# A change to a kernel

A Trainium2 kernel in raw Bass for eight cores. Each change is traced through the code before it is run; then its result is given, and at the end why.

## The inputs

From the reference program:

~~~python
D_MODEL = 1024
BATCH = 8
SEQ = 2048
DEPTH = 2
DEC_BATCH = 128
DEC_SEQ = 1
PAST_LEN = 16384
PAGE_SIZE = 128
N_MIXERS = 2
N_LAYERS_A = (DEPTH + 1) // 2
N_LAYERS_B = DEPTH // 2
D_FF = 2816
CONV_A_WIDTH = 31
CONV_B_WIDTH = 3
RMS_EPS = 1e-6
LN_EPS = 1e-5
FFN_RES_WEIGHT = 0.5
kernel_name = "hybrid_conformer_shortconv_decoder_step"
def setup_inputs(seed: int = 0) -> dict:
    key = jax.random.key(seed)
    ks = iter(jax.random.split(key, 32))
    f32 = jnp.float32
    D = D_MODEL
    def nrm(shape, scale):
        return jax.random.normal(next(ks), shape, f32) * scale
    def gain(shape):
        return 1.0 + 0.02 * jax.random.normal(next(ks), shape, f32)
    return {
        "x_prompt": nrm((BATCH, SEQ, D), 1.0),
        "x_sample": nrm((DEC_BATCH, DEC_SEQ, D), 1.0),
        "state_conv_a": nrm((N_LAYERS_A, DEC_BATCH, CONV_A_WIDTH - 1, D), 1.0),
        "state_conv_b": nrm((N_LAYERS_B, DEC_BATCH, CONV_B_WIDTH - 1, D), 1.0),
        "ffn1_norm": gain((DEPTH, D)),
        "ffn1_w_gate": nrm((DEPTH, D, D_FF), D ** -0.5),
        "ffn1_w_up": nrm((DEPTH, D, D_FF), D ** -0.5),
        "ffn1_w_down": nrm((DEPTH, D_FF, D), D_FF ** -0.5),
        "mix_norm": gain((DEPTH, D)),
        "ffn2_norm": gain((DEPTH, D)),
        "ffn2_w_gate": nrm((DEPTH, D, D_FF), D ** -0.5),
        "ffn2_w_up": nrm((DEPTH, D, D_FF), D ** -0.5),
        "ffn2_w_down": nrm((DEPTH, D_FF, D), D_FF ** -0.5),
        "final_norm": gain((D,)),
        "a_w_pw1": nrm((N_LAYERS_A, D, 2 * D), D ** -0.5),
        "a_b_pw1": nrm((N_LAYERS_A, 2 * D), 0.02),
        "a_w_dw": nrm((N_LAYERS_A, CONV_A_WIDTH, D), CONV_A_WIDTH ** -0.5),
        "a_b_dw": nrm((N_LAYERS_A, D), 0.02),
        "a_ln_g": gain((N_LAYERS_A, D)),
        "a_ln_b": nrm((N_LAYERS_A, D), 0.02),
        "a_w_pw2": nrm((N_LAYERS_A, D, D), D ** -0.5),
        "a_b_pw2": nrm((N_LAYERS_A, D), 0.02),
        "b_w_in": nrm((N_LAYERS_B, D, 3 * D), D ** -0.5),
        "b_w_conv": nrm((N_LAYERS_B, CONV_B_WIDTH, D), CONV_B_WIDTH ** -0.5),
        "b_w_out": nrm((N_LAYERS_B, D, D), D ** -0.5),
    }
~~~

## The kernel

This version passes the check below. Parts that the changes do not touch are left out, as marked.

~~~python
import collections
import contextlib
import numpy as np
import concourse.bass as bass
import concourse.mybir as mybir
from concourse.bass_utils import run_bass_kernel_spmd
F32 = mybir.dt.float32
BF16 = mybir.dt.bfloat16
U8 = mybir.dt.uint8
I16 = mybir.dt.int16
U32 = mybir.dt.uint32
AF = mybir.ActivationFunctionType
# ... lines 13 to 15 left out
D = 1024
DFF = 2816
SEQ = 2048
NSAMP = 16
TT = SEQ + NSAMP
KC = 8
CA_W = 31
CB_W = 3
TILES = [(0, 412), (412, 412), (824, 412), (1236, 412), (1648, 416)]
NT = len(TILES)
# ... lines 26 to 28 left out
FFN_GROUPS = [(0, 6), (6, 8), (14, 8)]
# ... lines 30 to 45 left out
NCONST = 416
PH = 4
# ... lines 48 to 55 left out
NSLOT = 6
SLOT_ELEMS = 2048
HB_W = 2080
O_X = 0
O_XN = O_X + KC * TT * 4
O_HB = O_XN + KC * TT * 2
O_WR = O_HB + KC * HB_W * 2
O_CONST = O_WR + NSLOT * SLOT_ELEMS * 2
O_WQP = O_CONST + NCONST * 4
O_MASK = O_WQP + NG * NTAP * 4
O_ONES = O_MASK + 64
O_ST = O_ONES + 256
O_RS = O_ST + 4096
# ... lines 69 to 78 left out
O_CSB = O_TS + 128
O_QS = O_CSB + 512
O_U = O_S
O_T = O_U + 16384
O_SB = O_T + 8192
# ... lines 84 to 91 stand in the diff
NORMAL_ORDER = [(jj, ti) for jj in range(2) for ti in range(NT)]
FIRST_ORDER = [(0, 0), (0, 1), (1, 0), (1, 1), (0, 2), (1, 2), (0, 3), (1, 3), (0, 4), (1, 4)]
FFN_NORM = [0, 2, 3, 5]
FFN_FIRST_UPDATE = [0, 4, 7, 11]
# ... lines 96 to 98 left out
NORM_GAIN = [C_FFN1N[0], C_MIXN[0], C_FFN2N[0], C_FFN1N[1], C_MIXN[1], C_FFN2N[1], C_FINN]
# ... lines 100 to 103 left out
    def __init__(self, by, name, step=1):
        self.by = by
        self.name = name
        self.step = step
        self.value = {}
        self.place = {}
# ... lines 110 to 113 left out
    def up(self, *key):
        self.total += self.step
        self.clock[self.by] = self.clock.get(self.by, 0) + self.step
        assert self.value.setdefault(key, self.total) == self.total, (self.name, key)
        self.place[key] = self.clock[self.by]
        return self.handle, self.step
    def at(self, *key):
        return self, self.value.get(key, self.step), self.place.get(key, self.step)
# ... lines 122 to 124 left out
    def new(self, *marks):
        out = []
        for mark in marks:
            if mark is None:
                continue
            sig, value, place = mark
            if self.covered.get(sig.by, 0) < place:
                self.covered[sig.by] = place
                out.append((sig.handle, value))
        return out
    def must(self, mark):
        sig, value, place = mark
        self.covered[sig.by] = max(self.covered.get(sig.by, 0), place)
        return sig.handle, value
def weight_units():
    def ffn(f):
        for j0, n in FFN_GROUPS:
# ... lines 142 to 150 left out
    for mp in range(4):
# ... lines 152 to 155 left out
        for kind in "chb":
            yield "bin", kind, cp
    for mp in range(4):
        yield "bout", mp
    yield from ffn(3)
UNITS = list(weight_units())
class Order:
# ... lines 163 to 170 stand in the diff
    def use_banks(self, n):
        self.banks = collections.deque(range(n))
    def bank(self):
        b = self.banks.popleft()
        self.banks.append(b)
        return b
# ... lines 177 to 184 left out
    def queue_norm(self, n, ti, rest=0):
        self.later.append((n, ti, -1))
        for _ in range(rest):
# ... lines 188 to 221 left out
        bank = self.stat()
# ... lines 223 to 239 left out
    def pair_done(self, f, j, last):
        yield "refill", (f, "gate", j - j % 2), last
        yield "refill", (f, "up", j - j % 2), last
    def first_group(self):
# ... lines 244 to 257 left out
        for i, (j, ti) in enumerate(order):
# ... lines 259 to 264 left out
            if i in squares:
                tt, c0 = squares[i]
                for c in range(c0, c0 + 4):
                    yield "square", 0, tt, c
            yield from self.pump(8 if i == 15 else 4)
            if i in sums:
# ... lines 271 to 276 stand in the diff
            for m in range(KC):
                yield (kind,) + key + (m, ti, self.bank())
# ... lines 279 to 283 left out
                elif 0 < ti < NT - 1 and m == 2:
                    self.queue_norm(nxt, ti - 1, 2)
# ... lines 286 to 376 stand in the diff
                yield from self.tiled_final_stage("down", FFN_FIRST_UPDATE[f] + gi, (f, gi))
                for mp in range(4):
                    yield "refill", (f, "down", j0, mp), ("down", f, gi, KC - 1, NT - 1)
# ... lines 380 to 388 left out
        elif c in (5, 7):
            yield "z_mean", i0 + (4 if c == 5 else 6)
        elif c in (6, 8):
# ... lines 392 to 395 left out
        elif c in (3, 4, 6, 8):
# ... lines 397 to 418 left out
        update = None
# ... lines 420 to 472 left out
        for ti in range(1, NT):
# ... lines 474 to 491 left out
        for mp in range(4):
# ... lines 493 to 499 left out
        for ti in range(NT):
# ... lines 501 to 528 left out
        for mp in range(4):
# ... lines 530 to 534 left out
    for step in Order().whole():
# ... lines 536 to 540 left out
SLOT, FOLLOWS = ring_slots()
# ... lines 542 to 547 left out
def emit(nc, signals):
    def din(name, shape):
        return nc.dram_tensor(name, list(shape), F32, kind="ExternalInput").ap()
    def dout(name, shape):
        return nc.dram_tensor(name, list(shape), F32, kind="ExternalOutput").ap()
# ... lines 553 to 568 left out
    nap = dout("nap", [D, 30])
    nas = dout("nas", [D, NSAMP * 30])
    nbp = dout("nbp", [D, 2])
    nbs = dout("nbs", [D, NSAMP * 2])
# ... lines 573 to 580 left out
    psum = es.enter_context(nc.psum_tensor("ps", [128, 8, 512], F32))
    def view(off, shape, dt):
        isz = 4 if dt in (F32, U32) else 2
        n = int(np.prod(shape))
        v = arena[:, off:off + n * isz].bitcast(dt)
        if len(shape) == 2:
            return v.rearrange("p (a b) -> p a b", a=shape[0])
        if len(shape) == 3:
            return v.rearrange("p (a b c) -> p a b c", a=shape[0], b=shape[1])
        return v
    X = view(O_X, [KC, TT], F32)
    XN = view(O_XN, [KC, TT], BF16)
    HB = view(O_HB, [KC, HB_W], BF16)
# ... lines 594 to 596 left out
    ST = view(O_ST, [2, 512], F32)
# ... lines 598 to 604 stand in the diff
    ACCB3 = view(O_RS + 3072, [512], BF16)
    ACCB = view(O_ACCB, [512], BF16)
# ... lines 607 to 637 left out
    CBB = XN[:, 0:4, 1536:2048]
    CQ = XN[:, 4:8, 1536:2048]
    MV = view(O_SQ + 4096, [2, 512], F32)
# ... lines 641 to 655 stand in the diff
    def signal(by, name, step=1):
        sig = signals.setdefault(name, Signal(by, name, step))
        sig.bind(es.enter_context(nc.semaphore(name)), clock)
        return sig
# ... lines 660 to 665 left out
    unit_in = [landing("unit_in%d" % s) for s in range(NSLOT)]
# ... lines 667 to 670 left out
    nas_out = landing("nas_out")
    states_out = landing("states_out")
# ... lines 673 to 675 left out
    produced = signal("pe", "produced")
    sevened = signal("pe", "sevened")
    downed = signal("pe", "downed")
    norm_summed = signal("pe", "norm_summed")
# ... lines 680 to 689 left out
    logged = signal("act", "logged")
# ... lines 691 to 696 stand in the diff
    mean_squared = signal("act", "mean_squared")
# ... lines 698 to 700 left out
    tap2_done = signal("act", "tap2_done")
# ... lines 702 to 709 stand in the diff
    taps_cast = signal("dve", "taps_cast")
# ... lines 711 to 724 left out
    weight_summed = signal("pool", "weight_summed")
# ... lines 726 to 728 left out
    def slot_view(u):
        rows = dict(FFN_GROUPS)[u[2]] if len(u) == 4 else KC
        return WR[:, SLOT[u], 0:rows * 256].rearrange("p (a b) -> p a b", a=rows)
# ... lines 732 to 746 left out
        r0, rows = u[2], dict(FFN_GROUPS)[u[2]]
# ... lines 748 to 750 left out
    def x_before(upd, m, ti):
        return updated.at(upd - 1, m, ti) if upd > 0 else x_piece(ti, m)
    def x_of_norm(n, ti, c):
        for upd, after in NORM_AFTER_UPDATE.items():
# ... lines 755 to 758 left out
        t0, w = TILES[ti]
# ... lines 760 to 797 left out
    def tensor(e):
        waits = Waits()
        new, must = waits.new, waits.must
        freed = {}
        def group(b, w, terms, done, onto=False):
            for k, (lhs, rhs, marks) in enumerate(terms):
                early = new(*marks)
                for x in early[:-1]:
                    e.wait_ge(*x)
                mm = e.matmul(psum[:, b, 0:w], lhs, rhs, start=(k == 0 and not onto), stop=(k == len(terms) - 1),
                              skip_group_check=onto)
                for x in early[-1:]:
                    mm._wait_ge(*x)
            if done is not None:
                mm.then_inc(*done)
# ... lines 813 to 817 left out
        def unit_mark(unit, half=1):
            if unit in UNITS[0:2] and half == 0:
                return half_in[UNITS.index(unit)].at(0)
            return unit_in[SLOT[unit]].at(unit)
        for x in new(ones_set.at(0)):
            e.wait_ge(*x)
        for what, *a in Order().whole():
# ... lines 825 to 849 left out
            elif what == "products":
                f, j, ti, bg, bu = a
                w = TILES[ti][1]
                ug, uu = (f, "gate", j - j % 2), (f, "up", j - j % 2)
                group(bg, w, xn_terms(ug, j % 2, FFN_NORM[f], ti, [unit_mark(ug, j % 2), freed.get(bg)]), None)
                group(bu, w, xn_terms(uu, j % 2, FFN_NORM[f], ti, [unit_mark(uu, j % 2), freed.get(bu)]), produced.up(f, j, ti))
# ... lines 856 to 897 stand in the diff
                j0, n = FFN_GROUPS[gi]
                ud = (f, "down", j0, m // 2)
                wv = slot_view(ud)
                first = [freed.get(b), gated.at(f, j0 + n - 2, ti), gated.at(f, j0 + n - 1, ti), unit_mark(ud)]
# ... lines 902 to 999 left out
    def scalar(e):
        waits = Waits()
        new, must = waits.new, waits.must
# ... lines 1003 to 1011 left out
        for what, *a in Order().whole():
# ... lines 1013 to 1077 left out
            elif what == "norm_apply":
# ... lines 1079 to 1084 left out
                if split_norm(n, ti) and c == KC - 1:
# ... lines 1086 to 1088 left out
                    e.dma_start(out=ydst[:, c - 1:c + 1, t0:t0 + w], in_=X[:, c - 1:c + 1, t0:t0 + w]).then_inc(*stored.up("y", ti, c))
            elif what == "gate":
                f, j, ti, bg, bu, s = a
                w = TILES[ti][1]
                for x in new(st_freed[s]):
                    e.wait_ge(*x)
                e.activation(out=ST[:, s, 0:w], in_=psum[:, bg, 0:w], func=AF.Silu)._wait_ge(
# ... lines 1096 to 1116 stand in the diff
            elif what == "pw1":
                c, ti, ba, bg, s = a
# ... lines 1119 to 1121 left out
                e.activation(out=ST[:, s, 0:w], in_=psum[:, bg, 0:w], func=AF.Sigmoid, bias=ccol(C_BPW1 + 8 + c), scale=1.0)._wait_ge(
# ... lines 1123 to 1200 left out
    def vector(e):
        waits = Waits()
        new, must = waits.new, waits.must
# ... lines 1204 to 1206 left out
        for what, *a in Order().whole():
            if what == "in_squares":
                squares_read = in_summed.at(a[0])
            elif what == "norm_apply":
# ... lines 1211 to 1217 left out
                if split_norm(n, ti):
                    both = psum[:, bank[0]:bank[1] + 1:bank[1] - bank[0], 0:w // 2]
                    of_x = X[:, c, t0:t0 + w].rearrange("p (h t) -> p h t", h=2)
                    for h0, h1 in ((0, 1), (1, 2)) if c == 2 else ((0, 2),):
                        done = e.scalar_tensor_tensor(out=of_x[:, h0:h1, :], in0=of_x[:, h0:h1, :], scalar=ccol(NORM_GAIN[n] + c),
                                                      in1=both[:, h0:h1, :], op0=ALU.mult, op1=ALU.mult)._wait_ge(
                            *must(rooted.at("rms", n, ti, h1 - 1)))
                    done.then_inc(*applied.up(n, ti, c))
                    continue
                e.scalar_tensor_tensor(out=dst[:, c, t0:t0 + w], in0=X[:, c, t0:t0 + w], scalar=ccol(NORM_GAIN[n] + c),
                                       in1=root_of(n, ti, bank), op0=ALU.mult, op1=ALU.mult)._wait_ge(
                    *must(rooted.at("rms", n, ti))).then_inc(*applied.up(n, ti, c))
            elif what == "gate":
                f, j, ti, bg, bu, s = a
                t0, w = TILES[ti]
# ... lines 1233 to 1283 stand in the diff
                    *must(silued.at(f, j + m, ti))).then_inc(*gated.up(f, j + m, ti))
            elif what == "down":
                f, gi, m, ti, b = a
                t0, w = TILES[ti]
                upd = FFN_FIRST_UPDATE[f] + gi
                for x in new(x_before(upd, m, ti)):
                    e.wait_ge(*x)
                if split_norm(NORM_AFTER_UPDATE.get(upd), ti) and m == KC - 1:
                    for h, cols in enumerate(halves(ti)):
                        xh = X[:, m, t0 + cols.start:t0 + cols.stop]
                        e.scalar_tensor_tensor(out=xh, in0=psum[:, b, cols], scalar=0.5, in1=xh, op0=ALU.mult, op1=ALU.add)._wait_ge(
# ... lines 1295 to 1430 left out
            elif what == "bout":
# ... lines 1432 to 1435 left out
                e.tensor_tensor(out=X[:, m, t0:t0 + w], in0=psum[:, b, 0:w], in1=X[:, m, t0:t0 + w], op=ALU.add)._wait_ge(
                    *must(bouted.at(m, ti))).then_inc(*updated.up(BOUT_UPDATE, m, ti))
    def gpsimd(e):
        waits = Waits()
        new, must = waits.new, waits.must
        tile_added = None
# ... lines 1442 to 1448 stand in the diff
            e.wait_ge(*x)
        for half in range(2):
            if half:
                load_x(e, 1)
            for v in range(2):
                c0 = half * 128
                e.dma_start(out=slot_view(UNITS[v])[:, :, c0:c0 + 128], in_=unit_source(UNITS[v])[:, :, c0:c0 + 128]).then_inc(
                    *(unit_in[v].up(UNITS[v]) if half else half_in[v].up(0)))
        for ti in range(2, NT):
# ... lines 1458 to 1460 left out
        for what, *a in Order().whole():
# ... lines 1462 to 1484 left out
            elif what == "norm_apply":
                n, ti, c, bank = a
                if on_pool(n, ti, c):
# ... lines 1488 to 1490 left out
                    e.tensor_tensor(out=X[:, c, t0:t0 + w], in0=X[:, c, t0:t0 + w], in1=pool_root(ti),
                                    op=ALU.mult).then_inc(*pool_applied.up(n, ti, c))
# ... lines 1493 to 1495 left out
            elif what == "refill":
                unit, last = a
                if unit in FOLLOWS:
                    for x in new(behind[last[0]].at(*last[1:])):
# ... lines 1500 to 1531 stand in the diff
                for x in new(evicted.at(i), ln_read[r]):
# ... lines 1533 to 1535 left out
                e.tensor_tensor(out=CQ[:, r, :], in0=cslot(i), in1=cslot(i), op=ALU.mult).then_inc(*ln_squared.up(i))
# ... lines 1537 to 1544 left out
        new = waits.new
# ... lines 1546 to 1707 left out
~~~

## The check

Each version is built for the chip and then run in the instruction-level simulator with its race detector on. The run must end, and the outputs must be finite and agree with the reference within bounds. A version can fail by a data race, a semaphore race, a deadlock, NaN or inf, wrong values, a read of memory that it has not written, or a refusal by the build. The simulator fills memory that was never written with NaN and refuses most reads of bytes that still belong to an earlier tile.

## Change 1, to the kernel above

~~~diff
--- before.py
+++ after.py
@@ -84,8 +84,8 @@
 NPAIR = 2
 TW = TILES[0][1]
 O_TSUM = O_S
-O_WSUM = O_TSUM + NPAIR * 3 * 4 * TW * 2
-O_ACCB = max(O_SB + 4096, O_QS + 512, O_WSUM + 12 * 1024)
+O_WSUM = O_TSUM + NPAIR * 4 * 4 * TW * 2
+O_ACCB = max(O_SB + 4096, O_QS + 512, O_WSUM + 4 * 1024)
 ARENA = O_ACCB + 1024
 X_PIECES = [4, 2, 2, 1, 1]
 SUM_AT = 3
@@ -163,8 +163,10 @@
     def __init__(self):
         self.use_banks(6)
         self.next_stat = 0
-        self.next_set = 0
-        self.sum_set = {}
+        self.sums_ahead = collections.deque()
+        self.sum_place = {}
+        self.made = set()
+        self.aside = collections.deque()
         self.next_st = 0
         self.later = collections.deque()
         self.sum_bank = {}
@@ -271,6 +273,9 @@
                 self.queue_norm(0, sums[i])
             if (j, ti) in ((1, 4), (3, 4), (5, 4)):
                 yield from self.pair_done(0, j, ("products", 0, j, ti))
+                yield from self.next_sums()
+        self.h_sums(0, 0, 0)
+        self.h_sums(0, 0, 1)
     def tiled_final_stage(self, kind, upd, key):
         nxt = NORM_AFTER_UPDATE[upd]
         for ti in range(NT):
@@ -286,91 +291,158 @@
                 elif ti == NT - 1 and m == 1:
                     self.queue_norm(nxt, ti - 1, 1)
         self.queue_norm(nxt, NT - 1)
-    def weight_sums(self, f, j):
-        self.sum_set[f, j] = self.next_set
-        self.next_set ^= 1
-        yield "weight_sums", f, j, self.sum_set[f, j]
-    def seven_products(self, f, j, p):
+    def plain_pair(self, f, j):
+        return j < (6 if f == 0 else 2)
+    def start_sums(self, f):
+        assert not self.sums_ahead
+        self.nsum = 0
+        for gi, (j0, n) in enumerate(FFN_GROUPS):
+            for j in range(j0, j0 + n, 2):
+                if not self.plain_pair(f, j):
+                    self.sums_ahead.extend([(f, "gate", j), (f, "up", j)])
+            if gi < len(FFN_GROUPS) - 1:
+                self.sums_ahead.extend((f, "down", j0, mp) for mp in range(4))
+    def next_sums(self):
+        if self.sums_ahead:
+            unit = self.sums_ahead.popleft()
+            self.sum_place[unit] = self.nsum % 3
+            self.nsum += 1
+            yield "weight_sums", unit, self.sum_place[unit], self.nsum == 3
+    def x_sums(self, f, gi, p, which):
+        for i in which:
+            self.aside.append(("x_sum", f, gi, p, i))
+    def h_sums(self, f, gi, p):
+        for i in (3, 1, 2, 4):
+            self.aside.append(("h_sum", f, gi, p, i))
+    def spare(self, n):
+        for _ in range(n):
+            if self.aside:
+                self.made.add(self.aside[0])
+                yield self.aside.popleft()
+    def seven(self, i, unit, banks, gi, p):
+        f = unit[0]
+        if i in (1, 5, 6, 7, 4):
+            kind = "h_sum" if unit[1] == "down" else "x_sum"
+            for need in {5: [1], 6: [2], 7: [3], 4: [4]}.get(i, []):
+                assert (kind, f, 0 if kind == "x_sum" and need in (1, 3) else gi, p, need) in self.made
+        yield "seven", i, unit, banks, gi, p, self.sum_place[unit]
+    def seven_products(self, f, j, p, release=False):
+        gi = sum(j >= j0 for j0, _ in FFN_GROUPS) - 1
         ga, gb, ua, ub, gc, uc = [self.banks.popleft() for _ in range(6)]
         self.banks.extend((gb, ub, ga, gc, ua, uc))
-        g = "gate", (ga, gb, gc)
-        u = "up", (ua, ub, uc)
-        key = f, j, p, self.sum_set[f, j]
-        yield ("seven", 1) + g + key
-        yield ("first_copy",) + g + key
-        yield ("seven", 2) + g + key
-        yield ("sum11",) + g + key
-        yield ("seven", 1) + u + key
-        yield ("first_copy",) + u + key
-        yield ("seven", 2) + u + key
-        yield ("sum11",) + u + key
+        g = "gate", (ga, gb, gc), f, j, p
+        u = "up", (ua, ub, uc), f, j, p
+        ug = (f, "gate", j), (ga, gb, gc), gi, p
+        uu = (f, "up", j), (ua, ub, uc), gi, p
+        key = f, j, p
+        yield from self.seven(1, *ug)
+        yield ("first_copy",) + g
+        yield from self.seven(2, *ug)
+        yield ("sum11",) + g
+        yield from self.seven(1, *uu)
+        yield ("first_copy",) + u
+        yield from self.seven(2, *uu)
+        yield ("sum11",) + u
         yield ("quarter", 0, 0, gb, ub, 0) + key
-        yield ("seven", 6) + g + key
-        yield ("second_copy",) + g + key
-        yield ("seven", 5) + g + key
-        yield ("seven", 6) + u + key
-        yield ("second_copy",) + u + key
-        yield ("seven", 7) + g + key
-        yield ("third_copy",) + g + key
-        yield ("sum22",) + g + key
-        yield ("seven", 5) + u + key
-        yield ("seven", 7) + u + key
-        yield ("third_copy",) + u + key
-        yield ("sum22",) + u + key
+        yield from self.spare(1)
+        yield from self.seven(6, *ug)
+        yield ("second_copy",) + g
+        yield from self.seven(5, *ug)
+        yield from self.seven(6, *uu)
+        yield ("second_copy",) + u
+        yield from self.seven(7, *ug)
+        yield ("third_copy",) + g
+        yield ("sum22",) + g
+        yield from self.seven(5, *uu)
+        yield from self.seven(7, *uu)
+        yield ("third_copy",) + u
+        yield ("sum22",) + u
         yield ("quarter", 1, 1, gb, ub, 1) + key
-        yield ("seven", 4) + g + key
+        yield from self.spare(1)
+        yield from self.seven(4, *ug)
         yield ("quarter_silu", 1, 0, ga, ua, 0) + key
-        yield ("seven", 3) + g + key
-        yield ("sum12",) + g + key
+        yield from self.seven(3, *ug)
+        yield ("sum12",) + g
         yield ("quarter_silu", 0, 1, gc, uc, 1) + key
-        yield ("seven", 4) + u + key
+        if release:
+            yield from self.next_sums()
+        yield from self.seven(4, *uu)
         yield ("quarter_gate", 1, 0, ga, ua, 0) + key
-        yield ("seven", 3) + u + key
-        yield ("sum12",) + u + key
+        yield from self.seven(3, *uu)
+        yield ("sum12",) + u
         yield ("quarter_gate", 0, 1, gc, uc, 1) + key
+        yield from self.spare(1)
+        if release:
+            yield from self.next_sums()
+    def seven_downs(self, f, gi, mp):
+        a0, b0, a1, b1, c0, c1 = [self.banks.popleft() for _ in range(6)]
+        self.banks.extend((b0, b1, c0, a0, c1, a1))
+        banks = (a0, b0, c0), (a1, b1, c1)
+        unit = f, "down", FFN_GROUPS[gi][0], mp
+        last = gi, mp, banks
+        for i, p, after in ((1, 0, "clone"), (1, 1, "clone"), (5, 0, "22c"), (2, 0, "11"), (6, 0, "12a"), (5, 1, "22c"), (2, 1, "11"),
+                            (6, 1, "12a"), (7, 0, "22a"), (3, 0, "12c"), (7, 1, "22a"), (4, 0, "21"), (3, 1, "12c"), (4, 1, "21")):
+            yield from self.seven(i, unit, banks[p], gi, p)
+            yield "down_clone" if after == "clone" else "down_add", unit, gi, mp, p, banks[p], after
+            if mp == 3:
+                if i == 6:
+                    self.x_sums(f, gi + 1, p, (2,))
+                if i == 4:
+                    self.x_sums(f, gi + 1, p, (4,))
+            if (i, p) in ((6, 1), (3, 0), (4, 0), (4, 1)):
+                yield from self.spare(1)
     def ffn(self, f, hold=3):
         rate = 4 if f == 1 else 2
+        self.start_sums(f)
         for gi, (j0, n) in enumerate(FFN_GROUPS):
+            last = gi == len(FFN_GROUPS) - 1
             if f == 0 and gi == 0:
                 yield from self.first_group()
             for j in range(j0, j0 + n, 2):
                 if f == 0 and gi == 0:
                     continue
-                if j + 2 < j0 + n:
-                    yield from self.weight_sums(f, j + 2)
                 if j == 0:
+                    yield from self.next_sums()
+                    yield from self.next_sums()
                     for it, (jj, ti) in enumerate(FIRST_ORDER):
                         item = yield from self.products(f, jj, ti)
                         yield from self.gate(item)
                         yield from self.pump(rate if it < hold else max(rate, 3), hold=it < hold)
-                        if 4 <= it < 8:
-                            yield "column_sum", f, 0, it - 4
+                        if it == 3:
+                            self.x_sums(f, 0, 0, (3, 1, 2, 4))
+                        yield from self.spare(1)
                     yield from self.pair_done(f, j + 1, ("products", f, j + 1, NT - 1))
+                    yield from self.next_sums()
+                    self.x_sums(f, 0, 1, (3, 1, 2, 4))
                     continue
                 yield from self.seven_products(f, j, 0)
                 if j > 2:
-                    yield from self.seven_products(f, j, 1)
+                    if not last and j + 2 == j0 + n:
+                        self.h_sums(f, gi, 0)
+                    yield from self.seven_products(f, j, 1, release=True)
+                    if not last and j + 2 == j0 + n:
+                        self.h_sums(f, gi, 1)
                 for jj in range(2):
                     item = yield from self.products(f, j + jj, NT - 1)
                     yield from self.gate(item)
-                    if j == 2:
-                        yield "column_sum", f, 1, 2 * jj
-                        yield "column_sum", f, 1, 2 * jj + 1
+                    yield from self.spare(3)
                 if j == 2:
-                    yield from self.seven_products(f, j, 1)
-                    yield from self.pair_done(f, j, ("seven", f, j, 1, "up", 3))
+                    yield from self.seven_products(f, j, 1, release=True)
+                    yield from self.pair_done(f, j, ("seven", (f, "up", j), 1, 3))
                 else:
                     yield from self.pair_done(f, j, ("products", f, j + 1, NT - 1))
-            if gi < len(FFN_GROUPS) - 1:
-                for m in range(KC):
-                    if m == 4:
-                        yield from self.weight_sums(f, j0 + n)
-                    for ti in range(NT):
-                        yield "down", f, gi, m, ti, self.bank()
-                    if f == 0 and gi == 0:
-                        yield "column_sum", 0, m // 4, m % 4
-                    if m % 2 == 1:
-                        yield "refill", (f, "down", j0, m // 2), ("down", f, gi, m, NT - 1)
+            if not last:
+                yield from self.spare(8)
+                for mp in range(4):
+                    yield from self.seven_downs(f, gi, mp)
+                    for m in (2 * mp, 2 * mp + 1):
+                        yield "down", f, gi, m, NT - 1, self.bank()
+                        yield from self.spare(1)
+                        if f == 0 and gi == 0 and m < 4:
+                            self.x_sums(0, 0, m // 2, ((3, 1)[m % 2],))
+                    yield from self.next_sums()
+                    yield "refill", (f, "down", j0, mp), ("down", f, gi, 2 * mp + 1, NT - 1)
+                yield from self.spare(8)
             else:
                 if f == 0:
                     yield ("taps_load",)
@@ -598,7 +670,7 @@
     RS = view(O_RS, [2, 512], F32)
     SQ = view(O_SQ, [KC, 512], BF16)
     SQF = view(O_SQ, [4, 512], F32)
-    TSUM = view(O_TSUM, [NPAIR * 3 * 4, TW], BF16)
+    TSUM = view(O_TSUM, [NPAIR * 4 * 4, TW], BF16)
     SQA = view(O_HB + 4 * HB_W * 2, [7, 512], F32)
     SQ0 = view(O_CB, [8, 512], F32)
     ACCB0 = view(O_HB + 4 * HB_W * 2 + 14336, [512], BF16)
@@ -641,15 +713,21 @@
     ID32 = CONST[:, C_ID32:C_ID32 + 32]
     WDW = CONST[:, C_WDW:C_WDW + KC * CA_W].rearrange("p (c k) -> p c k", c=KC)
     WCB = CONST[:, C_WCB:C_WCB + KC * CB_W].rearrange("p (c k) -> p c k", c=KC)
-    def weight_sum(s, kind, i):
-        n = s * 8 + (0 if kind == "gate" else 4) + i
-        return view(O_WQP + n * 1024 if n < 4 else O_WSUM + (n - 4) * 1024, [4, 128], BF16)
-    def column_sum(p, i):
+    def weight_sum(place, i, rows=4):
+        off = (O_WQP, O_WSUM, O_RS)[place] + i * 1024
+        return view(off, [rows, 128], BF16)
+    def pair_of_tiles(p):
+        return [slice(TILES[ti][0], TILES[ti][0] + TW) for ti in (2 * p, 2 * p + 1)]
+    def x_sum(p, i):
         if i == 1:
-            t0, w = TILES[2 * p + 1]
-            return XN[:, 0:4, t0:t0 + w]
-        n = (p * 3 + {2: 0, 3: 1, 4: 2}[i]) * 4
+            return XN[:, 0:4, pair_of_tiles(p)[1]]
+        n = (p * 4 + {3: 0, 2: 1, 4: 2}[i]) * 4
         return TSUM[:, n:n + 4, :]
+    def h_sum(p, i, rows):
+        if i == 1:
+            return HB[:, 0:rows, pair_of_tiles(p)[1]]
+        n = (p * 4 + {2: 1, 4: 2, 3: 3}[i]) * 4
+        return TSUM[:, n:n + rows, :]
     def ccol(c0, n=1):
         return CONST[:, c0:c0 + n]
     clock = {}
@@ -691,6 +769,7 @@
     rooted = signal("act", "rooted")
     silued = signal("act", "silued")
     copied = signal("act", "copied")
+    cloned = signal("act", "cloned")
     sigmoided = signal("act", "sigmoided")
     state_shifted = signal("act", "state_shifted")
     evicted = signal("act", "evicted")
@@ -702,8 +781,10 @@
     ones_set = signal("dve", "ones_set")
     applied = signal("dve", "applied")
     gated = signal("dve", "gated")
-    column_summed = signal("dve", "column_summed")
+    x_summed = signal("dve", "x_summed")
+    h_summed = signal("dve", "h_summed")
     quarter_summed = signal("dve", "quarter_summed")
+    part_added = signal("dve", "part_added")
     last_updated = signal("dve", "last_updated")
     updated = signal("dve", "updated")
     v_zeroed = signal("dve", "v_zeroed")
@@ -856,42 +937,61 @@
                 freed[bg] = silued.at(f, j, ti)
                 freed[bu] = gated.at(f, j, ti)
             elif what == "seven":
-                i, kind, (ba, bb, bc), f, j, p, s = a
-                n0, n1 = (slice(TILES[ti][0], TILES[ti][0] + TW) for ti in (2 * p, 2 * p + 1))
-                wv = slot_view((f, kind, j))
-                q = f, j, p, kind
+                i, unit, (ba, bb, bc), gi, p, place = a
+                f, kind, j = unit[:3]
+                n0, n1 = pair_of_tiles(p)
+                wv = slot_view(unit)
+                if kind == "down":
+                    r = dict(FFN_GROUPS)[j] // 2
+                    of = HB
+                    summed_at = [None] + [h_summed.at(f, gi, p, t) for t in range(1, 5)]
+                    columns = [None] + [h_sum(p, t, r) for t in range(1, 5)]
+                    ready = {2: [cloned.at(unit, p)], 6: [cloned.at(unit, p)], 7: [part_added.at(unit, p, "12a")],
+                             4: [updated.at(FFN_FIRST_UPDATE[f] + gi, 2 * unit[-1] + 1, 2 * p + 1)], 3: [part_added.at(unit, p, "22c")]}.get(i, [])
+                else:
+                    r = 4
+                    of = XN
+                    summed_at = [None] + [x_summed.at(f, 0 if t in (1, 3) else gi, p, t) for t in range(1, 5)]
+                    columns = [None] + [x_sum(p, t) for t in range(1, 5)]
+                    q = f, j, p, kind
+                    ready = {6: [copied.at(*q, 1)], 7: [copied.at(*q, 2)], 4: [copied.at(*q, 3)], 3: [quarter_summed.at(*q, 22)]}.get(i, [])
                 if i == 1:
-                    b, left, right = ba, wv[:, 0:4, 0:128], XN[:, 0:4, n0]
-                    marks = [unit_mark((f, kind, j)), freed.get(ba)]
+                    b, left, right = ba, wv[:, 0:r, 0:128], of[:, 0:r, n0]
+                    marks = [unit_mark(unit), freed.get(ba)]
+                    if kind == "down":
+                        n = dict(FFN_GROUPS)[j]
+                        marks += [freed.get(bb), gated.at(f, j + n - 2, 2 * p), gated.at(f, j + n - 1, 2 * p)]
                 elif i == 2:
-                    b, left, right = bb, wv[:, 4:8, 0:128], XN[:, 4:8, n0]
-                    marks = [freed.get(bb)]
+                    b, left, right = bb, wv[:, r:2 * r, 0:128], of[:, r:2 * r, n0]
+                    marks = [] if kind == "down" else [freed.get(bb)]
                 elif i == 3:
-                    b, left, right = bc, weight_sum(s, kind, 3), XN[:, 4:8, n1]
-                    marks = [weight_summed.at(f, j, kind, 3), quarter_summed.at(*q, 22)]
+                    b, left, right = bc, weight_sum(place, 3, r), of[:, r:2 * r, n1]
+                    marks = [weight_summed.at(unit, 3)]
                 elif i == 4:
-                    b, left, right = ba, wv[:, 4:8, 128:256], column_sum(p, 4)
-                    marks = [column_summed.at(f, p, 4), copied.at(*q, 3)]
+                    b, left, right = ba, wv[:, r:2 * r, 128:256], columns[4]
+                    marks = [summed_at[4]]
                 elif i == 5:
-                    b, left, right = bc, weight_sum(s, kind, 0), column_sum(p, 1)
-                    marks = [weight_summed.at(f, j, kind, 0), column_summed.at(f, p, 1), freed.get(bc)]
+                    b, left, right = bc, weight_sum(place, 0, r), columns[1]
+                    marks = [weight_summed.at(unit, 0), summed_at[1], freed.get(bc)]
                 elif i == 6:
-                    b, left, right = ba, weight_sum(s, kind, 1), column_sum(p, 2)
-                    marks = [weight_summed.at(f, j, kind, 1), column_summed.at(f, p, 2), copied.at(*q, 1)]
+                    b, left, right = ba, weight_sum(place, 1, r), columns[2]
+                    marks = [weight_summed.at(unit, 1), summed_at[2]]
                 else:
-                    b, left, right = ba, weight_sum(s, kind, 2), column_sum(p, 3)
-                    marks = [weight_summed.at(f, j, kind, 2), column_summed.at(f, p, 3), copied.at(*q, 2)]
-                group(b, TW, [(left[:, k, :], right[:, k, :], marks if k == 0 else []) for k in range(4)],
-                      sevened.up(*q, i), onto=i in (3, 4, 6, 7))
-                if i == 3:
-                    if kind == "gate":
-                        freed[ba] = silued.at(f, j + 1, 2 * p)
-                        freed[bb] = silued.at(f, j + 1, 2 * p + 1)
-                        freed[bc] = silued.at(f, j, 2 * p + 1)
-                    else:
-                        freed[ba] = gated.at(f, j + 1, 2 * p)
-                        freed[bb] = gated.at(f, j + 1, 2 * p + 1)
-                        freed[bc] = gated.at(f, j, 2 * p + 1)
+                    b, left, right = ba, weight_sum(place, 2, r), columns[3]
+                    marks = [weight_summed.at(unit, 2), summed_at[3]]
+                group(b, TW, [(left[:, k, :], right[:, k, :], marks + ready if k == 0 else []) for k in range(r)],
+                      sevened.up(unit, p, i), onto=i in (3, 4, 6, 7) or kind == "down" and i == 2)
+                if kind == "down" and i == 4:
+                    upd = FFN_FIRST_UPDATE[f] + gi
+                    m = 2 * unit[3]
+                    freed[ba] = updated.at(upd, m + 1, 2 * p)
+                    freed[bb] = updated.at(upd, m, 2 * p)
+                    freed[bc] = updated.at(upd, m, 2 * p + 1)
+                elif kind != "down" and i == 3:
+                    by = silued if kind == "gate" else gated
+                    freed[ba] = by.at(f, j + 1, 2 * p)
+                    freed[bb] = by.at(f, j + 1, 2 * p + 1)
+                    freed[bc] = by.at(f, j, 2 * p + 1)
             elif what == "down":
                 f, gi, m, ti, b = a
                 t0, w = TILES[ti]
@@ -1096,21 +1196,25 @@
                     *must(produced.at(f, j, ti))).then_inc(*silued.up(f, j, ti))
                 st_freed[s] = gated.at(f, j, ti)
             elif what in ("first_copy", "second_copy", "third_copy"):
-                kind, (ba, bb, bc), f, j, p, s = a
+                kind, (ba, bb, bc), f, j, p = a
                 q = f, j, p, kind
                 row = (0 if kind == "gate" else 1) + (2 if what == "second_copy" else 0)
                 i, n = {"first_copy": (1, 1), "second_copy": (6, 2), "third_copy": (7, 3)}[what]
                 for x in new(tile_added, copy_read[row]):
                     e.wait_ge(*x)
                 e.activation(out=SQF[:, row, 0:TW], in_=psum[:, ba, 0:TW], func=AF.Copy)._wait_ge(
-                    *must(sevened.at(*q, i))).then_inc(*copied.up(*q, n))
+                    *must(sevened.at((f, kind, j), p, i))).then_inc(*copied.up(*q, n))
                 copy_read[row] = quarter_summed.at(*q, {1: 11, 2: 12, 3: 22}[n])
+            elif what == "down_clone":
+                unit, gi, mp, p, (ba, bb, bc), after = a
+                e.activation(out=psum[:, bb, 0:TW], in_=psum[:, ba, 0:TW], func=AF.Copy)._wait_ge(
+                    *must(sevened.at(unit, p, 1))).then_inc(*cloned.up(unit, p))
             elif what in ("quarter", "quarter_silu"):
-                m, n, bg, bu, s, f, j, p, _ = a
+                m, n, bg, bu, s, f, j, p = a
                 ti = 2 * p + n
                 for x in new(st_freed[s]):
                     e.wait_ge(*x)
-                ready = sevened.at(f, j, p, "gate", 4) if (m, n) == (1, 0) else quarter_summed.at(f, j, p, "gate", 10 * m + n + 11)
+                ready = sevened.at((f, "gate", j), p, 4) if (m, n) == (1, 0) else quarter_summed.at(f, j, p, "gate", 10 * m + n + 11)
                 e.activation(out=ST[:, s, 0:TW], in_=psum[:, bg, 0:TW], func=AF.Silu)._wait_ge(
                     *must(ready)).then_inc(*silued.up(f, j + m, ti))
                 st_freed[s] = gated.at(f, j + m, ti)
@@ -1233,51 +1337,85 @@
                 jj = j - max(j0 for j0, _ in FFN_GROUPS if j0 <= j)
                 e.tensor_tensor(out=HB[:, jj, t0:t0 + w], in0=ST[:, s, 0:w], in1=psum[:, bu, 0:w], op=ALU.mult)._wait_ge(
                     *must(silued.at(f, j, ti))).then_inc(*gated.up(f, j, ti))
-            elif what == "column_sum":
-                f, p, step = a
-                n0, n1 = (slice(TILES[ti][0], TILES[ti][0] + TW) for ti in (2 * p, 2 * p + 1))
-                last = 5 if f == 0 else 1
-                if step == 0:
-                    if f == 1:
-                        for x in new(nas_out.at(KC - 1), states_out.at("nap")):
-                            e.wait_ge(*x)
-                    if f == 3:
-                        for x in new(states_out.at("nbs")):
-                            e.wait_ge(*x)
-                    e.tensor_tensor(out=column_sum(p, 3), in0=XN[:, 4:8, n1], in1=XN[:, 0:4, n1],
-                                    op=ALU.subtract).then_inc(*column_summed.up(f, p, 3))
-                elif step == 1:
-                    for x in new(produced.at(f, last, 2 * p + 1)):
-                        e.wait_ge(*x)
-                    e.tensor_tensor(out=column_sum(p, 1), in0=XN[:, 0:4, n1], in1=XN[:, 0:4, n0],
-                                    op=ALU.subtract)._wait_ge(*must(column_summed.at(f, p, 3))).then_inc(*column_summed.up(f, p, 1))
-                elif step == 2:
-                    e.tensor_tensor(out=column_sum(p, 2), in0=XN[:, 4:8, n1], in1=column_sum(p, 1),
-                                    op=ALU.subtract)._wait_ge(*must(column_summed.at(f, p, 1))).then_inc(*column_summed.up(f, p, 2))
-                else:
-                    e.tensor_tensor(out=column_sum(p, 4), in0=XN[:, 4:8, n0], in1=column_sum(p, 2),
-                                    op=ALU.subtract)._wait_ge(*must(column_summed.at(f, p, 2))).then_inc(*column_summed.up(f, p, 4))
+            elif what == "x_sum":
+                f, gi, p, i = a
+                n0, n1 = pair_of_tiles(p)
+                if i == 3 and f == 1:
+                    for x in new(nas_out.at(KC - 1), states_out.at("nap")):
+                        e.wait_ge(*x)
+                if i == 3 and f == 3:
+                    for x in new(states_out.at("nbs")):
+                        e.wait_ge(*x)
+                if i == 1:
+                    for x in new(produced.at(f, 5 if f == 0 else 1, 2 * p + 1), x_summed.at(f, 0, p, 3)):
+                        e.wait_ge(*x)
+                if gi > 0:
+                    for x in new(sevened.at((f, "down", FFN_GROUPS[gi - 1][0], 3), p, 6 if i == 2 else 4)):
+                        e.wait_ge(*x)
+                if i in (2, 4):
+                    for x in new(x_summed.at(f, 0, p, 1) if i == 2 else x_summed.at(f, gi, p, 2)):
+                        e.wait_ge(*x)
+                one, two = {1: (XN[:, 0:4, n1], XN[:, 0:4, n0]), 2: (XN[:, 4:8, n1], x_sum(p, 1)),
+                            3: (XN[:, 4:8, n1], XN[:, 0:4, n1]), 4: (XN[:, 4:8, n0], x_sum(p, 2))}[i]
+                e.tensor_tensor(out=x_sum(p, i), in0=one, in1=two, op=ALU.subtract).then_inc(*x_summed.up(f, gi, p, i))
+            elif what == "h_sum":
+                f, gi, p, i = a
+                j0, n = FFN_GROUPS[gi]
+                r = n // 2
+                n0, n1 = pair_of_tiles(p)
+                if i == 3:
+                    for x in new(gated.at(f, j0 + n - 2, 2 * p + 1), gated.at(f, j0 + n - 1, 2 * p + 1),
+                                 sevened.at((f, "down", FFN_GROUPS[gi - 1][0], 3), p, 7) if gi else None):
+                        e.wait_ge(*x)
+                elif i == 1:
+                    for x in new(gated.at(f, j0 + n - 1, 2 * p), h_summed.at(f, gi, p, 3)):
+                        e.wait_ge(*x)
+                elif (f, gi) != (0, 0):
+                    for x in new(sevened.at((f, "up", j0 + n - 2), p, 6 if i == 2 else 4)):
+                        e.wait_ge(*x)
+                if i in (2, 4):
+                    for x in new(h_summed.at(f, gi, p, 1 if i == 2 else 2)):
+                        e.wait_ge(*x)
+                one, two = {1: (HB[:, 0:r, n1], HB[:, 0:r, n0]), 2: (HB[:, r:n, n1], h_sum(p, 1, r)),
+                            3: (HB[:, r:n, n1], HB[:, 0:r, n1]), 4: (HB[:, r:n, n0], h_sum(p, 2, r))}[i]
+                e.tensor_tensor(out=h_sum(p, i, r), in0=one, in1=two, op=ALU.subtract).then_inc(*h_summed.up(f, gi, p, i))
+            elif what == "down_add":
+                unit, gi, mp, p, (ba, bb, bc), part = a
+                f = unit[0]
+                upd = FFN_FIRST_UPDATE[f] + gi
+                m = 2 * mp + (1 if part in ("21", "22a", "22c") else 0)
+                ti = 2 * p + (0 if part in ("11", "21") else 1)
+                b = {"11": bb, "22c": bc, "12c": bc}.get(part, ba)
+                ready = sevened.at(unit, p, {"11": 2, "22c": 5, "12c": 3, "12a": 6, "22a": 7, "21": 4}[part])
+                before = {"12c": part_added.at(unit, p, "12a"), "22a": part_added.at(unit, p, "22c")}.get(part, x_before(upd, m, ti))
+                done = [part_added.up(unit, p, part)] if part in ("12a", "22c") else [updated.up(upd, m, ti)]
+                t0 = TILES[ti][0]
+                for x in new(before):
+                    e.wait_ge(*x)
+                e.scalar_tensor_tensor(out=X[:, m, t0:t0 + TW], in0=psum[:, b, 0:TW], scalar=0.5, in1=X[:, m, t0:t0 + TW],
+                                       op0=ALU.mult, op1=ALU.add)._wait_ge(*must(ready)).then_inc(*done[0])
             elif what in ("sum11", "sum22", "sum12"):
-                kind, (ba, bb, bc), f, j, p, s = a
+                kind, (ba, bb, bc), f, j, p = a
                 q = f, j, p, kind
+                unit = f, kind, j
                 row = (0 if kind == "gate" else 1) + (2 if what == "sum12" else 0)
                 if what == "sum11":
-                    out, other, ready, mark, n = bb, bb, sevened.at(*q, 2), copied.at(*q, 1), 11
+                    out, other, ready, mark, n = bb, bb, sevened.at(unit, p, 2), copied.at(*q, 1), 11
                 elif what == "sum22":
                     out, other, ready, n = bb, bc, copied.at(*q, 3), 22
                     mark = (silued if kind == "gate" else gated).at(f, j, 2 * p)
                 else:
-                    out, other, ready, mark, n = bc, bc, sevened.at(*q, 3), copied.at(*q, 2), 12
+                    out, other, ready, mark, n = bc, bc, sevened.at(unit, p, 3), copied.at(*q, 2), 12
                 for x in new(mark):
                     e.wait_ge(*x)
                 e.tensor_tensor(out=psum[:, out, 0:TW], in0=SQF[:, row, 0:TW], in1=psum[:, other, 0:TW],
                                 op=ALU.add)._wait_ge(*must(ready)).then_inc(*quarter_summed.up(*q, n))
             elif what in ("quarter", "quarter_gate"):
-                m, n, bg, bu, s, f, j, p, _ = a
+                m, n, bg, bu, s, f, j, p = a
                 ti = 2 * p + n
                 t0 = TILES[ti][0]
                 jj = j + m - max(j0 for j0, _ in FFN_GROUPS if j0 <= j)
-                up = sevened.at(f, j, p, "up", 4) if (m, n) == (1, 0) else quarter_summed.at(f, j, p, "up", 10 * m + n + 11)
+                up = sevened.at((f, "up", j), p, 4) if (m, n) == (1, 0) else quarter_summed.at(f, j, p, "up", 10 * m + n + 11)
                 for x in new(up):
                     e.wait_ge(*x)
                 e.tensor_tensor(out=HB[:, jj, t0:t0 + TW], in0=ST[:, s, 0:TW], in1=psum[:, bu, 0:TW], op=ALU.mult)._wait_ge(
@@ -1442,7 +1580,7 @@
         acc_read = {}
         count = collections.Counter()
         ln_read = [None] * 4
-        set_read = [None] * 2
+        place_read = [None] * 3
         def load_unit(u):
             e.dma_start(out=slot_view(u), in_=unit_source(u)).then_inc(*unit_in[SLOT[u]].up(u))
         for x in new(x_in[0, 0].at(0)):
@@ -1500,32 +1638,31 @@
                         e.wait_ge(*x)
                     load_unit(FOLLOWS[unit])
             elif what == "weight_sums":
-                f, j, s = a
-                if f == 1 and j == 2:
+                unit, place, first_there = a
+                f, kind, j = unit[:3]
+                if unit == (1, "gate", 2):
                     for x in new(nas_out.at(KC - 1), states_out.at("nap")):
                         e.wait_ge(*x)
-                if f == 3 and j == 2:
+                if unit == (3, "gate", 2):
                     for x in new(states_out.at("nbs")):
                         e.wait_ge(*x)
-                for x in new(set_read[s]):
-                    e.wait_ge(*x)
-                for first in range(2):
-                    for kind in ("gate", "up"):
-                        wv = slot_view((f, kind, j))
-                        for x in new(unit_in[SLOT[f, kind, j]].at((f, kind, j))):
-                            e.wait_ge(*x)
-                        s0, s1, s2, s3 = (weight_sum(s, kind, i) for i in range(4))
-                        a11, a21 = wv[:, 0:4, 0:128], wv[:, 0:4, 128:256]
-                        a12, a22 = wv[:, 4:8, 0:128], wv[:, 4:8, 128:256]
-                        if first == 0:
-                            e.tensor_tensor(out=s0, in0=a21, in1=a22, op=ALU.add).then_inc(*weight_summed.up(f, j, kind, 0))
-                            e.tensor_tensor(out=s2, in0=a11, in1=a21, op=ALU.subtract).then_inc(*weight_summed.up(f, j, kind, 2))
-                        else:
-                            e.tensor_tensor(out=s1, in0=s0, in1=a11, op=ALU.subtract)._wait_ge(
-                                *must(weight_summed.at(f, j, kind, 0))).then_inc(*weight_summed.up(f, j, kind, 1))
-                            e.tensor_tensor(out=s3, in0=a12, in1=s1, op=ALU.subtract)._wait_ge(
-                                *must(weight_summed.at(f, j, kind, 1))).then_inc(*weight_summed.up(f, j, kind, 3))
-                set_read[s] = sevened.at(f, j, 1, "up", 3)
+                if first_there:
+                    for x in new(rooted.at("rms", FFN_NORM[f], NT - 1), norm_summed.at(0, 3)):
+                        e.wait_ge(*x)
+                for x in new(place_read[place], unit_in[SLOT[unit]].at(unit)):
+                    e.wait_ge(*x)
+                r = dict(FFN_GROUPS)[j] // 2 if kind == "down" else 4
+                wv = slot_view(unit)
+                s0, s1, s2, s3 = (weight_sum(place, i, r) for i in range(4))
+                a11, a21 = wv[:, 0:r, 0:128], wv[:, 0:r, 128:256]
+                a12, a22 = wv[:, r:2 * r, 0:128], wv[:, r:2 * r, 128:256]
+                e.tensor_tensor(out=s0, in0=a21, in1=a22, op=ALU.add).then_inc(*weight_summed.up(unit, 0))
+                e.tensor_tensor(out=s2, in0=a11, in1=a21, op=ALU.subtract).then_inc(*weight_summed.up(unit, 2))
+                e.tensor_tensor(out=s1, in0=s0, in1=a11, op=ALU.subtract)._wait_ge(
+                    *must(weight_summed.at(unit, 0))).then_inc(*weight_summed.up(unit, 1))
+                e.tensor_tensor(out=s3, in0=a12, in1=s1, op=ALU.subtract)._wait_ge(
+                    *must(weight_summed.at(unit, 1))).then_inc(*weight_summed.up(unit, 3))
+                place_read[place] = sevened.at(unit, 1, 3)
             elif what == "ln_square":
                 (i,) = a
                 r = i % 4
~~~

### Trace

1. The hunks, in order.
 - Arena: `O_WSUM` follows four TSUM rows per pair, and WSUM shrinks to 4 KiB.
 - Order state: `sums_ahead`, `sum_place`, `made`, `aside`.
 - `first_group`: `next_sums` after each pair, then `h_sums` for both pairs.
 - `ffn`: `seven_downs` replaces `down` on tiles 0..3 of non-last groups.
 - Views: `weight_sum` has places WQP, WSUM, RS; `x_sum` and `h_sum` share TSUM.
 - Signals: `cloned`, `x_summed`, `h_summed`, `part_added`.
 - PE: `seven` also serves `down`.
 - ACT: `down_clone` copies PSUM to PSUM.
 - DVE: `x_sum`, `h_sum`, `down_add`.
 - Pool: `weight_sums` per unit, with `place_read`.

2. Space. TSUM grows from 2·3·4·412·2 = 19776 to 2·4·4·412·2 = 26368 bytes. WSUM now ends at 30464 past `O_S`, against 32064 before. The other terms of the `max` are unchanged, so the arena does not grow.

3. Is the algebra right? `s0`=A21+A22, `s1`=s0−A11, `s2`=A11−A21, `s3`=A12−s1; T1=B12−B11, T2=B22−T1, T3=B22−B12, T4=B21−T2. For `down`, bank `ba` holds P1, then +P6 (U2), +P7 (U3), +P4 (C21). `bb` is a clone of P1 plus P2 (C11). `bc` holds P5, then P5+P3. X[m0,n1] receives U2 ("12a") and P5+P3 ("12c"), which is C12. X[m1,n1] receives P5 ("22c") and U3 ("22a"), which is C22. Each `updated` key rises once, on the last addition to its block.

4. Does P2 accumulate onto the clone? `onto=... kind == "down" and i == 2` gives `start=False` onto data that ACT wrote. The Trainium skill's PSUM page says that ACT writes leave `has_written` alone, and that a matmul without `first_mm` adds only where the bit is set. So every column 0..411 of `bb` needs its bit set earlier. FFN rotates six banks. Before any `seven_downs`, each was last started by products, sevens or a `down` of width 412 or 416 from column 0. In f=0 the first group's products cycle through all six. Later onto-matmuls and DVE writes clear nothing. All 412 bits are set, so the add takes place.

5. Is the clone ordered? Seven 1 waits `freed.get(bb)` as well as `freed.get(ba)`, and ACT waits `sevened.at(unit, p, 1)`, so earlier readers of `bb` are done. Sevens 2 and 6 wait `cloned`. Seven 7 waits "12a", seven 3 waits "22c", and seven 4 waits `updated(..., 2mp+1, 2p+1)`, which "22a" raises. No engine meets PE in a bank unordered. `freed` for `ba`, `bb`, `bc` names "21", "11" and "12c", the last readers of each.

6. Order of sums, f=0. There are 24 units: down(0) ×4, eight gate/up, down(6) ×4, eight gate/up. The first three are made in `first_group` in places 0, 1, 2. Loop mp=0 emits down 3 into place 0 after sevens of down 0; mp=1 gate 6 into 1; mp=2 up 6 into 2; mp=3 gate 8 into 0. Pair 6 releases up 8 into place 1 after the gate's seven 3, then gate 10 into place 2 after the up's. Pair 18 makes up 20, the last. Each `place_read` names `sevened(unit, 1, 3)`, which precedes in the common order and is the last read of a sum.

7. Order, f=1. gate 2 and up 2 come before `FIRST_ORDER`, and gate 4 after it. Pair 2 releases up 4 and down 0; pair 4 releases down 1 and down 2; mp=0 gives down 3. With six ring slots, each unit's load follows a release issued earlier on Pool, for example down 0 after gate 0. No wait points forward, so no cycle shows.

8. Can a refill overwrite a slot while Pool sums it? Pool issue order alone would not settle that. The refill waits for PE work that follows sevens, and those waited `weight_summed`. The new pair mark `("seven", (f, "up", j), 1, 3)` matches `sevened.up(unit, p, i)`; the `behind` table itself is left out.

9. Place 2 is `O_RS`, which the norm also uses. The first write there waits `rooted(..., NT-1)` and `norm_summed.at(0, 3)`. Could the norm still be using RS? The refill just before waits `produced` of (5,4) or (1,4), and those products needed the applied tile. The next norm's root needs a PE sum issued after every seven, so the tail is closed too.

10. TSUM sharing. x_sum 3 keeps row 0; sums 2 and 4 share rows 1 and 2 between x and h; h_sum 3 has row 3. h_sum 2 and 4 wait sevens 6 and 4 of the group's last up. x_sum 2 and 4 of gi>0 wait sevens 6 and 4 of down mp=3. h_sum 3 waits seven 7 of the previous down group. Row 3 at gi=0 follows x_sum 3 on DVE, which waited `nas_out` and `states_out` for f=1, `nbs` for f=3.

11. In-place sums. x_sum 1 overwrites XN of odd tiles after `produced(f, 5 or 1, 2p+1)` and after x_sum 3; later whole products do not touch the overwritten tile. h_sum 1 overwrites HB after both even- and odd-tile `gated` waits; plain `down` in those groups reads only tile 4, and the last group has no h_sum. Same-engine reads wait on `x_summed` or `h_summed`.

12. Is a sum ever emitted late? f=1: p=0 x_sums go out at it=3..6; p=1 gets three inside pair 2's first half and the fourth beside products. h_sums p=0 start in pair 4's second half, and `spare(8)` drains the rest. f=0's x_sums 3 and 1 are queued by m=3, ahead of 2 and 4 at mp=3. The asserts hold.

13. Legality. `down_add` has one PSUM tensor input; the clone writes fp32; Pool touches SBUF only. Tuple lengths match each unpacking: quarters now carry eight fields, sevens six. For r=3 a sum takes 768 of its 1024 bytes.

14. Left-out lines, such as the handler of `taps_load`, cannot be checked here. Place 0 is last read in f=0 by pair 18, the same pair that last read the old set 0.

15. No fault is found. The riskiest access is P2 onto the ACT clone; full-width earlier matmuls in each bank, with `2: [cloned.at(unit, p)]`, close it. The forecast is a pass, with residual doubt over unprinted users of the overlaid buffers.

Verdict before the run: it passes the check (chance of passing: 77 in 100).

### Result

The version passed the check. It also gave the right result on a Trainium2 chip.

## Why change 1 passed

A near version failed with a data race:

~~~text
PsumBankConflict: PSUM bank conflict (core 0): PE WRITE(ps) and the earlier DVE READ(ps) both use PSUM bank 0, partitions 0-31, and nothing orders them: the earlier instruction is DVE instruction #86 and engine PE is only synchronized with DVE instructions through #85.
[cut]
~~~

From that version to this one:

~~~diff
--- before.py
+++ after.py
@@ -948,5 +948,5 @@
                     columns = [None] + [h_sum(p, t, r) for t in range(1, 5)]
                     ready = {2: [cloned.at(unit, p)], 6: [cloned.at(unit, p)], 7: [part_added.at(unit, p, "12a")],
-                             4: [part_added.at(unit, p, "22a")], 3: [part_added.at(unit, p, "22c")]}.get(i, [])
+                             4: [updated.at(FFN_FIRST_UPDATE[f] + gi, 2 * unit[-1] + 1, 2 * p + 1)], 3: [part_added.at(unit, p, "22c")]}.get(i, [])
                 else:
                     r = 4
~~~

The place most easily broken is the last write into bank `ba` in `seven_downs`. Seven 4 adds P4 to the finished U3, which makes C21, while DVE's "22a" reads U3 from the same bank. The wait must cover the count that "22a" raises. `down_add` raises `part_added` only for "12a" and "22c"; "22a" raises `updated.up(upd, m, ti)` with m = 2mp+1 and ti = 2p+1. The passing entry, `updated.at(FFN_FIRST_UPDATE[f] + gi, 2 * unit[-1] + 1, 2 * p + 1)`, is exactly that key.

The near version waits on `part_added.at(unit, p, "22a")`, a key that nothing raises. `at` answers with `self.value.get(key, self.step)` and `self.place.get(key, self.step)`, so the mark's place is DVE's first increment, long covered, and `new` drops it. The message reports a PE write and a DVE read in bank 0, with PE synchronized through #85 only. Only the wait of seven 4 differs, so the pair is seven 4 against "22a", and the numbers point to p = 0: seven 7 for p = 1 has just waited for "12a" of p = 1, the `down_add` directly before it. The message does not name the pair.

The deciding rule is the code's: an unknown key becomes an old count without an error. The Trainium skill's PSUM page adds that two engines in one bank and quadrant at once collide. The near version on a chip: not run.

The trace in hindsight. The forecast was right. Step 5 decided it: seven 4 waits for `updated(..., 2mp+1, 2p+1)`, "which "22a" raises", the very line in which the near version differs.

Step 10 is false in two places for f=0, gi=0. "h_sum 2 and 4 wait sevens 6 and 4 of the group's last up" does not hold, since `elif (f, gi) != (0, 0)` skips that wait. "Row 3 at gi=0 follows x_sum 3 on DVE" does not hold either: `first_group` queues the h_sums before any x_sum of f=0. In step 12, "`spare(8)` drains the rest" is not so for f=1: three h_sums go out in pair 4's second half and the other five beside its two tile-4 products, so `spare(8)` finds nothing left; the order still holds.

Steps 7, 8, 9 and 14 lean on left-out lines (`ring_slots`, `behind`, `taps_load`). The simulator pass settles those doubts for the checker; the chip run shows only a right result there.

To carry over. When a wait is moved to a new signal, find the `up` with the same signal and key and check that it belongs to the last reader of the bank, because here `at` turns a key that nothing raises into an old count.
